# A change to a kernel

A Trainium2 kernel in raw Bass. Each change is traced through the code before it is run; then its result is given, and at the end why.

## The inputs

From the reference program:

~~~python
D_MODEL = 1024
BATCH = 1
SEQ = 512
DEPTH = 1
DEC_BATCH = 1
DEC_SEQ = 32
PAST_LEN = 256
CHUNK = 64
POOL_WIDTH = 512
POOL_GROUPS = 4
POOL_GROUP_DIM = POOL_WIDTH // POOL_GROUPS
POOL_WINDOWS = (2, 4, 8, 16)
POOL_STATE = max(POOL_WINDOWS) - 1
SB_HEADS = 8
SB_HEAD_DIM = 64
SB_WIDTH = SB_HEADS * SB_HEAD_DIM
Q_BLOCK = 128
D_FF = 4 * D_MODEL
PLE_DIM = 256
IN_WIDTH = POOL_WIDTH + 3 * SB_WIDTH + 2 * D_MODEL
EPS = 1e-6
kernel_name = "stickbreak_pool_hybrid_step"
_drawn_inputs = setup_inputs
def setup_inputs(seed: int = 0) -> dict:
    key = jax.random.key(seed)
    ks = jax.random.split(key, 24)
    f32 = jnp.float32
    def nrm(k, shape, scale):
        return jax.random.normal(k, shape, f32) * scale
    return {
        "x_prompt": nrm(ks[0], (BATCH, SEQ, D_MODEL), 1.0),
        "x_sample": nrm(ks[1], (DEC_BATCH, DEC_SEQ, D_MODEL), 1.0),
        "cache_k": nrm(ks[2], (DEPTH, DEC_BATCH, PAST_LEN, SB_HEADS, SB_HEAD_DIM), 1.0),
        "cache_v": nrm(ks[3], (DEPTH, DEC_BATCH, PAST_LEN, SB_HEADS, SB_HEAD_DIM), 1.0),
        "state_pool": nrm(ks[4], (DEPTH, DEC_BATCH, POOL_STATE, POOL_WIDTH), 1.0),
        "p_prompt": nrm(ks[5], (DEPTH, BATCH, SEQ, PLE_DIM), 1.0),
        "p_sample": nrm(ks[6], (DEPTH, DEC_BATCH, DEC_SEQ, PLE_DIM), 1.0),
        "g_mix": 1.0 + nrm(ks[7], (DEPTH, D_MODEL), 0.05),
        "w_in": nrm(ks[8], (DEPTH, D_MODEL, IN_WIDTH), D_MODEL ** -0.5),
        "b_gate": nrm(ks[9], (DEPTH, 2 * D_MODEL), 0.1),
        "w_pool_grp": nrm(ks[10], (DEPTH, POOL_GROUPS, POOL_GROUP_DIM, POOL_GROUP_DIM), POOL_GROUP_DIM ** -0.5),
        "pool_scale": 1.0 + nrm(ks[11], (DEPTH, POOL_WIDTH), 0.1),
        "w_pool_up": nrm(ks[12], (DEPTH, POOL_WIDTH, D_MODEL), POOL_WIDTH ** -0.5),
        "w_sb_up": nrm(ks[13], (DEPTH, SB_WIDTH, D_MODEL), SB_WIDTH ** -0.5),
        "w_out": nrm(ks[14], (DEPTH, D_MODEL, D_MODEL), D_MODEL ** -0.5),
        "g_mlp": 1.0 + nrm(ks[15], (DEPTH, D_MODEL), 0.05),
        "w_up": nrm(ks[16], (DEPTH, D_MODEL, D_FF), D_MODEL ** -0.5),
        "w_down": nrm(ks[17], (DEPTH, D_FF, D_MODEL), D_FF ** -0.5),
        "g_ple": 1.0 + nrm(ks[18], (DEPTH, D_MODEL), 0.05),
        "w_ple_gate": nrm(ks[19], (DEPTH, D_MODEL, D_MODEL), D_MODEL ** -0.5),
        "w_ple_proj": nrm(ks[20], (DEPTH, PLE_DIM, D_MODEL), PLE_DIM ** -0.5),
        "g_final": 1.0 + nrm(ks[21], (D_MODEL,), 0.05),
    }
def setup_inputs(seed=0):
    import zlib
    import numpy as np
    out = dict(_drawn_inputs(seed))
    spreads = {}
    factors = {'b_gate': 2.691, 'g_ple': 23.213}
    for name, (base, spread) in spreads.items():
        noise = np.random.default_rng([zlib.crc32(name.encode()), seed]).standard_normal(out[name].shape)
        drawn = base * np.exp(spread * noise) if base else spread * noise
        out[name] = __import__('jax').numpy.asarray(drawn.astype(out[name].dtype))
    for name, factor in factors.items():
        out[name] = (out[name] * factor).astype(out[name].dtype)
    return out
~~~

## The kernel

This version passes the check below. Parts that the changes do not touch are left out, as marked.

~~~python
from contextlib import ExitStack
import numpy as np
import concourse.bass as bass
from concourse import mybir
ALU = mybir.AluOpType
ACT = mybir.ActivationFunctionType
F32 = mybir.dt.float32
F32R = mybir.dt.float32r
P = 128
D_MODEL = 1024
SEQ = 512
DEC = 32
PAST = 256
TOK = SEQ + DEC
HALF = TOK // 2
HEADS = 8
DH = 64
PAIRS = HEADS * DH // P
GROUPS = 4
WINDOWS = (2, 4, 8, 16)
STATE = max(WINDOWS) - 1
D_FF = 4 * D_MODEL
PLE = 256
EPS = 1e-6
KT = D_MODEL // P
QB = SEQ // P
S1_PER = 8
POOL_SQUARES = KT // 2
T_MIX = PAIRS * S1_PER
T_OUT = T_MIX + KT
T_MLP = T_OUT + KT
CHUNKS = D_FF // D_MODEL
MLP_PER = 2 * KT
T_PLE = T_MLP + CHUNKS * MLP_PER
N_TILES = T_PLE + KT
W_RING = 4
RAW_RING = 2
AHEAD = W_RING - 1
N_GRP = T_MIX
N_VS = N_GRP + GROUPS + KT // 2
N_POOL = [N_GRP + GROUPS + m + (m >= KT // 2) for m in range(KT)]
N_ATT = N_GRP + GROUPS + KT + 1
N_OUT = N_ATT + KT
# ... lines 44 to 55 stand in the diff
ZS = HEADS * DEC
PADW = STATE + SEQ + STATE + DEC
U_PROMPT = STATE
U_STATE = STATE + SEQ
U_SAMPLE = U_STATE + STATE
LOG_EXP = "natural_log_exp_and_others"
SIGMOID = "sigmoid_and_others"
def result_slot(n):
    return n % 4 if n < 4 or n >= N_ATT else n % 2
def taken_by(n):
    return n + 2 if n in (N_STAT1 - 1, N_STAT2 - 1) else n if n in (N_STAT1, N_STAT2) else n + 1
# ... lines 67 to 85 left out
def hybrid_step_kernel(nc, w_tiles, x_t, p_t, ck_t, cv, state_t, w_grp, w_ple, vecs,
                       y_t, k_t, v_t, pool_t):
    ctx = ExitStack()
    with ctx:
# ... lines 90 to 96 left out
        a_hi = sb("a_hi", [P, KT * TOK], F32R)
        a_lo = sb("a_lo", [P, KT * TOK], F32R)
        b_hi = sb("b_hi", [P, KT * TOK], F32R)
        b_lo = sb("b_lo", [P, KT * TOK], F32R)
        xt = sb("xt", [P, KT, TOK])
        gates = sb("gates", [P, 2 * KT, TOK])
        rn = sb("rn", [P, TOK])
        ev = sb("ev", [P, 3, 576])
        upad = sb("upad", [P, GROUPS, PADW])
        ysb = sb("ysb", [P, PAIRS, TOK])
# ... lines 107 to 117 left out
        mean0 = [sb("mean0_hi", [P, TOK], F32R), sb("mean0_lo", [P, TOK], F32R)]
# ... lines 119 to 122 left out
        def halves(ap):
            return ap.rearrange("p (a c) -> p a c", a=2)
        def cols(buf, k, lo=0, hi=TOK):
            return buf[:, k * TOK + lo:k * TOK + hi]
        def result(n):
            s = result_slot(n)
            return psum[:, 2 * s:2 * s + 2, 0:HALF]
        def pair_result(j, i):
            return result(j if isinstance(i, int) and i == 0 else S1_PER + j)
# ... lines 132 to 135 left out
        zs2_ps = psum[0:DEC, 5, 0:ZS]
        os_ps = psum[:, 6, 0:ZS]
        QOF, KOF, VOF, SOF, GOF = 0, TOK, 2 * TOK, 2 * TOK + SEQ, KT * TOK - GROUPS * P
        MOF = SOF + Z_COLS
        assert MOF + TOK <= GOF
# ... lines 141 to 147 stand in the diff
        acc = work[:, 0:TOK]
        var = work[:, TOK:2 * TOK]
        p_raw = gates[:, 0:2, :]
        wp_raw = gates[:, 2:6, 0:SEQ]
        pr_of, wp_of = 0, 2 * TOK
        taken = sem("taken")
# ... lines 154 to 165 left out
        full = sem("full")
# ... lines 167 to 169 left out
        xlo_done = sem("xlo_done")
        pool_own = sem("pool_own")
        sq_done = sem("sq_done")
# ... lines 173 to 184 left out
        kv_out = [sem("k_out"), sem("v_out")]
# ... lines 186 to 197 left out
        y_done = sem("y_done")
# ... lines 199 to 203 left out
        ybhi_done = sem("ybhi_done")
        yblo_done = sem("yblo_done")
        sig_done = sem("sig_done")
        mix_done = sem("mix_done")
        bhi_done = sem("bhi_done")
        blo_done = sem("blo_done")
        res_done = sem("res_done")
# ... lines 211 to 215 left out
        psig_done = sem("psig_done")
        fin_done = sem("fin_done")
        out_done = sem("out_done")
        pool_out = sem("pool_out")
        block = ctx.enter_context(nc.Block())
# ... lines 221 to 228 stand in the diff
                elif n < 2:
                    part = slice(n * D_MODEL // 2, (n + 1) * D_MODEL // 2)
                    sp.dma_start(raw[:, 0, part], w_tiles[0, :, part]).then_inc(half_in[n], 16)
                else:
                    sp.dma_start(raw[:, 1, :], w_tiles[1, :, :]).then_inc(raw_in[1], 16)
            with sp.Fori(1, N_TILES // RAW_RING) as r:
# ... lines 235 to 237 left out
            for k in range(KT):
                sp.wait_ge(fin_done, k + 1)
                sp.dma_start(y_t[k, :, :], xt[:, k, :]).then_inc(out_done, 16)
            sp.wait_ge(out_done, 16 * KT)
        @block.gpsimd
        def _(pool):
# ... lines 244 to 262 left out
            for k in range(POOL_SQUARES):
                x, e = xt[:, k, :], ev[:, 1 + k % 2, 0:TOK]
                pool.wait_ge(x_in[k], 16)
                if k == 0:
                    pool.tensor_tensor(acc, x, x, ALU.mult).then_inc(sq_added, 1)
                else:
                    link(pool.tensor_tensor(e, x, x, ALU.mult))
                    pool.wait_ge(sq_added, k)
                    pool.tensor_tensor(acc, acc, e, ALU.add).then_inc(sq_added, 1)
            def window_sums(g):
                pool.wait_ge(taken, 4 + g * S1_PER)
# ... lines 274 to 285 left out
            def window_mean(g, src):
# ... lines 287 to 289 left out
                pool.tensor_scalar(full_sum, full_sum, 1.0 / w, None, ALU.mult)
                link(pool.tensor_tensor(early, early, invc[:, 0:w], ALU.mult))
                pool.wait_ge(pool_out, 32 * (g + 1))
                pool.tensor_tensor(u[:, U_PROMPT:PADW], mean, u[:, U_PROMPT:PADW], ALU.subtract)\
# ... lines 294 to 299 left out
            for g in range(HEADS):
# ... lines 301 to 304 left out
                if g == HEADS - 2:
                    window_mean(g // 2, sums)
                pool.wait_ge(prob_done, g + 1)
                mask_diagonals(pm_done)
                if g % 2 == 0 and g != HEADS - 2:
                    window_mean(g // 2, sums)
            new = work_s2.rearrange("p (h q) -> p h q", h=HEADS)
            for ready, done in ((sp_done, spm_done), (prob_done, pm_done)):
# ... lines 313 to 318 stand in the diff
            def split(t, i=0, per=0, left=None):
                if left is None:
                    left = results_by(t - W_RING)
                s = t % W_RING
                act.wait_ge(raw_in[t % RAW_RING], 16 * (t // RAW_RING + t % RAW_RING) + i * (16 * per // RAW_RING))
                if left is not None:
                    act.wait_ge(full, left + i * per)
                act.activation(w_hi[:, s, :, :].rearrange("p k c -> p (k c)"), raw[:, t % RAW_RING, :],
                               ACT.Copy).then_inc(whi_done, 1)
            def input_hi(k, g):
                act.activation(cols(a_hi, k), xt[:, k, :], ACT.Copy, scale=g[:, k:k + 1]).then_inc(xhi_done, 1)
            def square(k, n0):
                if k >= 2:
                    act.wait_ge(sq_added, n0 + k - 1)
                act.activation(ev[:, 1 + k % 2, 0:TOK], xt[:, k, :], ACT.Square).then_inc(sq_done, 1)
# ... lines 334 to 337 left out
            def tables(name):
                act.preload_act_table_set(name)
            def half(n, done):
                part = slice(n * D_MODEL // 2, (n + 1) * D_MODEL // 2)
                act.wait_ge(half_in[n], 16)
                act.activation(w_hi[:, 0, :, :].rearrange("p k c -> p (k c)")[:, part], raw[:, 0, part],
                               ACT.Copy).then_inc(done, 1)
            tables(LOG_EXP)
            half(0, half_hi_done)
            act.wait_ge(vec_in, 16)
            for k in range(KT):
                act.wait_ge(x_in[k], 16)
# ... lines 350 to 356 stand in the diff
            for k in range(POOL_SQUARES, KT):
                square(k, 0)
                if k == POOL_SQUARES + 1:
                    split(2)
            act.wait_ge(grp_in, 16)
            act.activation(b_hi[:, GOF:GOF + GROUPS * P], ev[:, 0, 0:GROUPS * P], ACT.Copy).then_inc(ghi_done, 1)
# ... lines 363 to 373 left out
            def stick_hi(hh, i):
                g = 2 * i + hh
                act.wait_ge(spm_done, g * QB + QB)
                act.activation(b_hi[:, SOF:SOF + Z_COLS], work[:, :], ACT.Copy).then_inc(shi_done, 1)
# ... lines 378 to 381 left out
            def prob_hi(hh, i):
                g = 2 * i + hh
                act.wait_ge(pm_done, g * QB + QB)
                act.activation(b_hi[:, SOF:SOF + Z_COLS], work[:, :], ACT.Copy).then_inc(phi_done, 1)
            def mean_hi(g):
                act.wait_ge(mean_done, g + 1)
                out = mean_part(0, g)
                act.activation(out[:, 0:SEQ], upad[:, g, U_PROMPT:U_STATE], ACT.Copy)
                act.activation(out[:, SEQ:TOK], upad[:, g, U_SAMPLE:PADW], ACT.Copy).then_inc(mhi_done, 1)
# ... lines 391 to 393 left out
            def pair(i):
                first = isinstance(i, int) and i == 0
                last = isinstance(i, int) and i == PAIRS - 1
                if not first:
                    split(AHEAD + 0, i, S1_PER, 0)
                act.wait_ge(taken, 1 + i * S1_PER)
                act.activation(b_hi[:, QOF:QOF + TOK], ev[:, 0, 0:TOK], ACT.Copy).then_inc(qkhi_done, 1)
                split(AHEAD + 1, i, S1_PER, 1)
                act.wait_ge(taken, 2 + i * S1_PER)
                act.activation(b_hi[:, KOF:KOF + TOK], ev[:, 1, 0:TOK], ACT.Copy).then_inc(qkhi_done, 1)
                act.dma_start(k_t[i, :, :], ev[:, 1, 0:TOK]).then_inc(kv_out[0], 16)
                if not first:
                    prob(1, i - 1)
                split(AHEAD + 2, i, S1_PER, 2)
                if not first:
                    prob_hi(1, i - 1)
                chain(0, i)
                split(AHEAD + 3, i, S1_PER, 3)
                stick_hi(0, i)
                act.wait_ge(taken, 3 + i * S1_PER)
                act.dma_start(v_t[i, :, :], ev[:, 2, 0:TOK]).then_inc(kv_out[1], 16)
                act.wait_ge(vt_done, i + 1)
                act.activation(b_hi[:, VOF:VOF + SEQ], o_ps, ACT.Copy).then_inc(vhi_done, 1)
                split(AHEAD + 4, i, S1_PER, 4)
                if last:
                    tables(SIGMOID)
                    for m in range(KT):
# ... lines 421 to 438 stand in the diff
            with act.Fori(1, PAIRS - 1) as i:
                pair(i)
            pair(PAIRS - 1)
            def group_hi(g):
                act.wait_ge(full, N_GRP + g + 1)
                act.activation(halves(cols(a_hi, PAIRS + g)), result(N_GRP + g), ACT.Copy,
# ... lines 445 to 458 stand in the diff
            act.activation(work_s2, zs2_ps, ACT.Abs).then_inc(act_own, 1)
            act.wait_ge(act_own, 2 * HEADS + 2)
            act.activation(work_s, work_s, ACT.Exp, scale=-1.0).then_inc(act_own, 1)
            act.activation(work_s2, work_s2, ACT.Exp, scale=-1.0).then_inc(act_own, 1)
# ... lines 463 to 468 stand in the diff
            act.activation(work_s2, zs2_ps, ACT.Exp).then_inc(prob_done, 1)
            tables(SIGMOID)
            act.wait_ge(y_done, HEADS + 2)
            act.activation(av[:, :, SEQ:TOK], ysb[:, :, SEQ:TOK], ACT.Copy).then_inc(ybhi_done, 1)
            act.wait_ge(taken, T_MIX)
            for m in range(KT):
                sigmoid(KT + m)
            for m in range(KT):
                if m % 2 == 0:
# ... lines 478 to 484 stand in the diff
            for m in range(KT):
                split(T_OUT + m + AHEAD)
# ... lines 487 to 492 stand in the diff
                    act.wait_ge(taken, taken_by(N_STAT1))
                    root(2)
                if j % MLP_PER < KT:
                    k = j % MLP_PER
                    act.wait_ge(h_done, c * KT + (j // MLP_PER * KT + k + 1))
                    act.activation(cols(b_hi, k), work[:, (k % 2) * TOK:(k % 2 + 1) * TOK],
                                   ACT.Copy).then_inc(hhi_done, 1)
                elif last:
                    m = j - KT
                    act.wait_ge(taken, N_MLP + c * MLP_PER + j + 1)
                    input_hi(m, g_ple)
                    square(m, 2 * KT)
# ... lines 505 to 508 left out
            for j in range(1, MLP_PER):
                mlp(CHUNKS - 1, j, last=True)
            act.wait_ge(ple_in, 32)
            act.activation(b_hi[:, pr_of:pr_of + 2 * TOK].rearrange("p (k t) -> p k t", k=2), p_raw,
                           ACT.Copy).then_inc(pt_done, 1)
            act.activation(b_hi[:, wp_of:wp_of + 4 * SEQ].rearrange("p (k t) -> p k t", k=4), wp_raw,
                           ACT.Copy).then_inc(pt_done, 1)
            act.wait_ge(taken, taken_by(N_STAT2))
            root(3)
            tables(SIGMOID)
            for m in range(KT):
                if T_PLE + m + AHEAD < N_TILES:
                    split(T_PLE + m + AHEAD)
                act.wait_ge(taken, taken_by(gate_result(m)))
# ... lines 523 to 530 stand in the diff
            for s in kv_out:
                act.wait_ge(s, 16 * PAIRS)
        @block.tensor
        def _(pe):
            def product(out, hi, lo, rhi, rlo, first, last, check=True):
                pe.matmul(out, hi, rhi, start=first, stop=False, skip_group_check=True)
                pe.matmul(out, hi, rlo, start=False, stop=False, skip_group_check=True)
                return pe.matmul(out, lo, rhi, start=False, stop=last, skip_group_check=True)
            def take(n, i=0, per=0):
                before = result_before(n) if isinstance(i, int) and i == 0 else n - 2
                if before is not None:
                    pe.wait_ge(taken, taken_by(before) + i * per)
            def dense(base, s, ks, acts, ready=None, weights_ready=None):
                for q, (k, wk) in enumerate(ks):
                    if ready is not None:
                        pe.wait_ge(*ready(k))
                    if weights_ready is not None and k % (KT // 2) == 0:
                        pe.wait_ge(*weights_ready(k))
                    hi, lo = acts
                    for h in range(2):
                        pe.matmul(base[:, h, :], w_hi[:, s, wk, :], cols(hi, k, h * HALF, (h + 1) * HALF),
                                  start=(q == 0), stop=False, skip_group_check=True)
                    for h in range(2):
                        pe.matmul(base[:, h, :], w_hi[:, s, wk, :], cols(lo, k, h * HALF, (h + 1) * HALF),
                                  start=False, stop=False, skip_group_check=True)
                    for h in range(2):
                        mm = pe.matmul(base[:, h, :], w_lo[:, s, wk, :],
                                       cols(hi, k, h * HALF, (h + 1) * HALF),
                                       start=False, stop=(q == len(ks) - 1), skip_group_check=True)
                return mm
            def weights(t, i=0, per=0):
                pe.wait_ge(wlo_done, t + 1 + i * per)
            ALL = [(k, k) for k in range(KT)]
            A = (a_hi, a_lo)
            B = (b_hi, b_lo)
            def tile(j, i):
                weights(j, i, S1_PER)
                take(j, i, S1_PER)
                dense(pair_result(j, i), j % W_RING, ALL, A).then_inc(full, 1)
# ... lines 570 to 596 left out
            def outputs(hh, i):
# ... lines 598 to 601 left out
                else:
                    pe.wait_ge(y_done, g)
# ... lines 604 to 609 left out
            def v_rows(i):
                pe.wait_ge(taken, 3 + i * S1_PER)
                if not (isinstance(i, int) and i == 0):
                    pe.wait_ge(y_done, 2 * i)
# ... lines 614 to 616 left out
            def group(g):
# ... lines 618 to 627 left out
                mm.then_inc(full, 1)
            def pool_part(m):
# ... lines 630 to 632 left out
                dense(result(n), t % W_RING, [(PAIRS + k, m % 2 * 4 + k) for k in range(4)], A,
                      (lambda k: (taken, N_GRP + 1 + k - PAIRS)) if m == 0 else None).then_inc(full, 1)
            def pair(i):
                first = isinstance(i, int) and i == 0
                if first:
                    dense(result(0), 0, ALL, A, lambda k: (xlo_done, k + 1),
                          lambda k: (half_lo_done, 1) if k < KT // 2 else (wlo_done, 1)).then_inc(full, 1)
# ... lines 640 to 649 left out
                if first:
                    pe.wait_ge(var_done, 1)
                    tile(3, i)
                    pe.wait_ge(taken, 4)
# ... lines 654 to 691 left out
            mm.then_inc(full, 1)
            pool_part(4)
            pool_part(5)
            pe.wait_ge(spm_done, HEADS * QB + 1)
# ... lines 696 to 705 left out
            pe.wait_ge(pm_done, HEADS * QB + 1)
            pe.wait_ge(taken, N_VS + 1)
# ... lines 708 to 717 left out
            for m in range(KT):
# ... lines 719 to 723 left out
                dense(result(n), t % W_RING, [(k, m % 2 * 4 + k) for k in range(4)], A).then_inc(full, 1)
            for m in range(KT):
                t, n = T_OUT + m, N_OUT + m
                weights(t)
                take(n)
                dense(result(n), t % W_RING, ALL, B,
                      (lambda k: (blo_done, k + 1)) if m == 0 else None).then_inc(full, 1)
            def mlp(c, j):
                t, n, up = T_MLP + j, mlp_result(j), j % MLP_PER < KT
                weights(t, c, MLP_PER)
                if isinstance(c, int) and c == 0:
                    take(n)
                else:
                    pe.wait_ge(taken, n - (2 if j == 3 else 3) + c * MLP_PER)
                ready = None
                if isinstance(c, int) and c == 0 and j == 0:
                    ready = lambda k: (xlo_done, KT + k + 1)
                if j == KT:
                    ready = lambda k: (hlo_done, c * KT + (k + 1))
                dense(result(n), t % W_RING, ALL, A if up else B, ready).then_inc(full, 1)
            mlp(0, 0)
            take(N_STAT1)
            pe.wait_ge(sq_added, 2 * KT)
            stats(N_STAT1).then_inc(full, 1)
            with pe.Fori(0, CHUNKS - 1) as c:
                for j in range(1, MLP_PER + 1):
# ... lines 750 to 770 stand in the diff
                                     k == 0, k == 1)
                mm.then_inc(full, 1)
            take(N_STAT3)
            pe.wait_ge(sq_added, 4 * KT)
            stats(N_STAT3).then_inc(full, 1)
        @block.vector
        def _(dve):
# ... lines 778 to 782 left out
            def split(t, i=0, per=0):
                s = t % W_RING
                dve.wait_ge(whi_done, t + 1 + i * per)
                dve.tensor_tensor(w_lo[:, s, :, :].rearrange("p k c -> p (k c)"), raw[:, t % RAW_RING, :],
                                  w_hi[:, s, :, :].rearrange("p k c -> p (k c)"), ALU.subtract).then_inc(wlo_done, 1)
            def input_lo(k, g, n0):
                dve.wait_ge(xhi_done, n0 + k + 1)
                dve.scalar_tensor_tensor(out=cols(a_lo, k), in0=xt[:, k, :], scalar=g[:, k:k + 1],
                                         in1=cols(a_hi, k), op0=ALU.mult, op1=ALU.subtract).then_inc(xlo_done, 1)
            def add_square(k, n0):
                dve.wait_ge(sq_done, n0 - POOL_SQUARES + k + 1)
                e = ev[:, 1 + k % 2, 0:TOK]
                if k == 0:
                    dve.tensor_copy(acc, e).then_inc(sq_added, 1)
                else:
                    dve.wait_ge(sq_added, n0 + k)
                    dve.tensor_tensor(acc, acc, e, ALU.add).then_inc(sq_added, 1)
            def embeddings_lo():
                dve.wait_ge(pt_done, 2)
                dve.tensor_tensor(b_lo[:, pr_of:pr_of + 2 * TOK].rearrange("p (k t) -> p k t", k=2), p_raw,
                                  b_hi[:, pr_of:pr_of + 2 * TOK].rearrange("p (k t) -> p k t", k=2),
                                  ALU.subtract).then_inc(ptlo_done, 1)
                dve.tensor_tensor(b_lo[:, wp_of:wp_of + 4 * SEQ].rearrange("p (k t) -> p k t", k=4), wp_raw,
                                  b_hi[:, wp_of:wp_of + 4 * SEQ].rearrange("p (k t) -> p k t", k=4),
                                  ALU.subtract).then_inc(ptlo_done, 1)
            def inverse_rms(sums, nth, signal):
                dve.tensor_scalar(halves(var), sums, -1.0 / D_MODEL, EPS, ALU.mult, ALU.add).then_inc(signal, 1)
                dve.wait_ge(root_done, nth)
                r, t = ev[:, 1, 0:TOK], ev[:, 2, 0:TOK]
                link(dve.scalar_tensor_tensor(out=t, in0=r, scalar=-0.5, in1=r, op0=ALU.mult, op1=ALU.mult))
                link(dve.tensor_tensor(t, t, var, ALU.mult))
                link(dve.scalar_tensor_tensor(out=rn[:, :], in0=t, scalar=1.5, in1=r, op0=ALU.add, op1=ALU.mult))
            def normed(n, out, i=0, per=0, banks=None):
                dve.wait_ge(full, n + 1 + i * per)
                return dve.tensor_tensor(halves(out), result(n) if banks is None else banks, halves(rn[:, :]), ALU.mult)
            def half(n, hi_done, done):
                part = slice(n * D_MODEL // 2, (n + 1) * D_MODEL // 2)
                dve.wait_ge(hi_done, 1)
                dve.tensor_tensor(w_lo[:, 0, :, :].rearrange("p k c -> p (k c)")[:, part], raw[:, 0, part],
                                  w_hi[:, 0, :, :].rearrange("p k c -> p (k c)")[:, part],
                                  ALU.subtract).then_inc(done, 1)
            half(0, half_hi_done, half_lo_done)
            dve.wait_ge(vec_in, 16)
            for k in range(KT):
# ... lines 827 to 833 stand in the diff
                if k == POOL_SQUARES + 1:
                    split(2)
            dve.wait_ge(ghi_done, 1)
            dve.tensor_tensor(b_lo[:, GOF:GOF + GROUPS * P], ev[:, 0, 0:GROUPS * P],
                              b_hi[:, GOF:GOF + GROUPS * P], ALU.subtract).then_inc(glo_done, 1)
# ... lines 839 to 841 left out
            def stick(hh, i):
                g = 2 * i + hh
                dve.wait_ge(ln_done, g + 1)
                dve.scalar_tensor_tensor(out=work[:, :], in0=z_ps, scalar=0.0, in1=work[:, :],
                                         op0=ALU.max, op1=ALU.add).then_inc(sp_done, 1)
            def stick_lo(hh, i):
                dve.wait_ge(shi_done, 2 * i + hh + 1)
                dve.tensor_tensor(b_lo[:, SOF:SOF + Z_COLS], work[:, :], b_hi[:, SOF:SOF + Z_COLS],
                                  ALU.subtract).then_inc(slo_done, 1)
            def prob_lo(hh, i):
                dve.wait_ge(phi_done, 2 * i + hh + 1)
                dve.tensor_tensor(b_lo[:, SOF:SOF + Z_COLS], work[:, :], b_hi[:, SOF:SOF + Z_COLS],
                                  ALU.subtract).then_inc(plo_done, 1)
            def head_out(hh, i):
                r = slice(DH * hh, DH * hh + DH)
                dve.wait_ge(o_done, 2 * i + hh + 1)
                dve.tensor_copy(ysb[r, i, 0:SEQ], o_ps[r, :]).then_inc(y_done, 1)
            def gate(jj, i):
                j = 4 + jj
                dve.wait_ge(full, j + 1 + i * S1_PER)
                dve.tensor_tensor(halves(gates[:, 4 * i + jj, :]), pair_result(j, i), halves(rn[:, :]), ALU.mult)\
                   .then_inc(taken, 1)
            def mean_lo(g):
                dve.wait_ge(mhi_done, g + 1)
                hi, lo = mean_part(0, g), mean_part(1, g)
                dve.tensor_tensor(lo[:, 0:SEQ], upad[:, g, U_PROMPT:U_STATE], hi[:, 0:SEQ], ALU.subtract)
                dve.tensor_tensor(lo[:, SEQ:TOK], upad[:, g, U_SAMPLE:PADW], hi[:, SEQ:TOK], ALU.subtract)\
                   .then_inc(mlo_done, 1)
            def group_lo(g):
                dve.wait_ge(ghi_done, g + 2)
                dve.scalar_tensor_tensor(out=halves(cols(a_lo, PAIRS + g)), in0=result(N_GRP + g),
                                         scalar=pscale[:, g:g + 1], in1=halves(cols(a_hi, PAIRS + g)),
                                         op0=ALU.mult, op1=ALU.subtract).then_inc(taken, 1)
            def pair(i):
                first = isinstance(i, int) and i == 0
                last = isinstance(i, int) and i == PAIRS - 1
                q, k, v = (ev[:, n, 0:TOK] for n in range(3))
                if not first:
                    split(AHEAD + 0, i, S1_PER)
                dve.wait_ge(full, 1 + i * S1_PER)
                dve.scalar_tensor_tensor(out=halves(q), in0=pair_result(0, i), scalar=DH ** -0.5, in1=halves(rn[:, :]),
                                         op0=ALU.mult, op1=ALU.mult).then_inc(taken, 1)
                dve.wait_ge(taken, 1 + i * S1_PER)
                for h in range(2):
                    r = slice(DH * h, DH * (h + 1))
                    dve.tensor_copy(qbd[r, i, DEC * h:DEC * (h + 1)], q[r, SEQ:TOK])
# ... lines 888 to 895 stand in the diff
                dve.tensor_copy(kst[:, i, :], k[:, SEQ:TOK])
# ... lines 897 to 904 stand in the diff
                normed(2, v, i, S1_PER, pair_result(2, i)).then_inc(taken, 1)
                dve.wait_ge(taken, 3 + i * S1_PER)
                dve.tensor_copy(vst[:, i, :], v[:, SEQ:TOK])
                if not first:
                    head_out(1, i - 1)
                    stick(0, i)
                    split(AHEAD + 3, i, S1_PER)
                dve.wait_ge(full, 4 + i * S1_PER)
                u = upad[:, i, :]
                dve.tensor_tensor(u[:, U_PROMPT:U_PROMPT + HALF], pair_result(3, i)[:, 0, :], rn[:, 0:HALF], ALU.mult)
                dve.tensor_tensor(u[:, U_PROMPT + HALF:U_STATE], pair_result(3, i)[:, 1, 0:SEQ - HALF],
                                  rn[:, HALF:SEQ], ALU.mult)
# ... lines 917 to 922 stand in the diff
                dve.wait_ge(vhi_done, i + 1)
                dve.tensor_tensor(b_lo[:, VOF:VOF + SEQ], o_ps, b_hi[:, VOF:VOF + SEQ], ALU.subtract)\
                   .then_inc(vlo_done, 1)
                split(AHEAD + 4, i, S1_PER)
                gate(0, i)
                split(AHEAD + 5, i, S1_PER)
                if last:
                    dve.wait_ge(mean_done, GROUPS)
                gate(1, i)
# ... lines 932 to 951 stand in the diff
            pair(PAIRS - 1)
            ah = a_hi[:, 0:PAIRS * TOK].rearrange("p (k t) -> p k t", k=PAIRS)
            al = a_lo[:, 0:PAIRS * TOK].rearrange("p (k t) -> p k t", k=PAIRS)
            def heads_lo(nth, c):
                dve.wait_ge(ybhi_done, nth)
                dve.tensor_tensor(al[:, :, c], ysb[:, :, c], ah[:, :, c], ALU.subtract).then_inc(yblo_done, 1)
            def gated(n, g, nth):
                dve.wait_ge(sig_done, nth)
                dve.wait_ge(full, n + 1)
                dve.tensor_tensor(halves(gates[:, g, :]), result(n), halves(gates[:, g, :]), ALU.mult)\
# ... lines 962 to 967 stand in the diff
            split(T_MIX + 1 + AHEAD)
            prob_lo(1, PAIRS - 1)
            gated(N_POOL[2], 2, 3)
# ... lines 971 to 977 stand in the diff
            dve.scalar_tensor_tensor(out=work_s, in0=zs_ps, scalar=0.0, in1=work_s, op0=ALU.max, op1=ALU.add)
# ... lines 979 to 984 stand in the diff
            for h in range(2):
                r = slice(DH * h, DH * (h + 1))
                o = os_ps.rearrange("p (k q) -> p k q", k=PAIRS)
                dve.tensor_copy(ysb[r, :, SEQ:TOK], o[r, :, DEC * h:DEC * (h + 1)]).then_inc(y_done, 1)
# ... lines 989 to 1004 stand in the diff
            for m in range(KT):
                split(T_OUT + m + AHEAD)
                add_residual(N_OUT + m, m)
                input_lo(m, g_mlp, KT)
                add_square(m, KT)
            def mlp(c, j, last=False):
                split(T_MLP + j + AHEAD, c, MLP_PER)
                n = mlp_result(j)
                if isinstance(c, int) and c == 0 and j == 0:
                    dve.wait_ge(full, N_STAT1 + 1)
                    inverse_rms(result(N_STAT1), 2, taken)
                if j % MLP_PER < KT:
# ... lines 1017 to 1020 left out
                    normed(n, h, c, MLP_PER).then_inc(taken, 1)
                    dve.wait_ge(taken, taken_by(n) + c * MLP_PER)
                    dve.scalar_tensor_tensor(out=h, in0=h, scalar=0.0, in1=h, op0=ALU.max, op1=ALU.mult)\
                       .then_inc(h_done, 1)
                    dve.wait_ge(hhi_done, c * KT + (nth + 1))
                    dve.tensor_tensor(cols(b_lo, k), h, cols(b_hi, k), ALU.subtract).then_inc(hlo_done, 1)
                else:
                    m = j - KT
                    add_residual(n, m, c, MLP_PER)
                    if last:
                        input_lo(m, g_ple, 2 * KT)
                        add_square(m, 2 * KT)
            mlp(0, 0)
            with dve.Fori(0, CHUNKS - 1) as c:
                for j in range(1, MLP_PER + 1):
                    mlp(c, j)
            for j in range(1, MLP_PER):
                mlp(CHUNKS - 1, j, last=True)
# ... lines 1039 to 1056 stand in the diff
                dve.scalar_tensor_tensor(out=xt[:, m, :], in0=xt[:, m, :], scalar=g_fin[:, m:m + 1],
                                         in1=rn[:, :], op0=ALU.mult, op1=ALU.mult).then_inc(fin_done, 1)
_SHAPES = [("y_t", (KT, P, TOK)), ("k_t", (PAIRS, P, TOK)), ("v_t", (PAIRS, P, TOK)),
           ("pool_t", (2, P, GROUPS, STATE))]
def kernel(x_prompt, x_sample, cache_k, cache_v, state_pool, p_prompt, p_sample,
# ... lines 1062 to 1116 left out
~~~

## The check

Each version is built for the chip and then run in the instruction-level simulator with its race detector on. The run must end, and the outputs must be finite and agree with the reference within bounds. A version can fail by a data race, a semaphore race, a deadlock, NaN or inf, wrong values, a read of memory that it has not written, or a refusal by the build. The simulator fills memory that was never written with NaN and refuses most reads of bytes that still belong to an earlier tile.

## Change 1, to the kernel above

~~~diff
--- before.py
+++ after.py
@@ -44,12 +44,13 @@
 N_STAT1 = N_OUT + KT + 1
 N_MLP = N_STAT1
 N_STAT2 = N_MLP + CHUNKS * MLP_PER + 1
-N_PLE = N_STAT2
-N_STAT3 = N_PLE + 2 * KT
+N_STAT3 = N_STAT2 + 2 * KT
 def mlp_result(j):
     return N_MLP + j if j else N_STAT1 - 1
 def gate_result(m):
-    return N_PLE + 2 * m if m else N_STAT2 - 1
+    return N_STAT2 + 2 * m - 1
+def ple_result(m):
+    return N_STAT2 + 2 * m + 2 - (m == KT - 1)
 Z_OFF = (0, 512, 1024, 896)
 Z_LEN = tuple(SEQ - P * b for b in range(QB))
 Z_COLS = sum(Z_LEN)
@@ -141,7 +142,7 @@
         gates_flat = gates[:, :, :].rearrange("p k t -> p (k t)")
         window = [gates_flat[:, 2 * KT * TOK - n * PADW:][:, 0:PADW] for n in (1, 2)]
         def mean_part(part, g):
-            return mean0[part][:, :] if g == 0 else (b_hi, b_lo)[part][:, (QOF, KOF, MOF)[g - 1]:][:, 0:TOK]
+            return mean0[part][:, :] if g == 0 else (b_hi, b_lo)[part][:, (MOF, QOF, KOF)[g - 1]:][:, 0:TOK]
         work_s = work[:, 0:2 * ZS]
         work_s2 = work[0:DEC, 2 * ZS:3 * ZS]
         vsn = work[0:DEC, 3 * ZS:3 * ZS + HEADS * DH]
@@ -221,8 +222,8 @@
         N_CONST = STATE + 1 + 5
         @block.sync
         def _(sp):
-            first = (("w", 0), ("x", 0), ("x", 1), ("w", 1), ("x", 2), ("x", 3), ("x", 4), ("w", 2), ("x", 5),
-                     ("x", 6), ("x", 7))
+            first = (("w", 0), ("x", 0), ("x", 1), ("w", 1), ("x", 2), ("x", 3), ("x", 4), ("x", 5), ("x", 6),
+                     ("w", 2), ("x", 7))
             for what, n in first:
                 if what == "x":
                     sp.dma_start(xt[:, n, :], x_t[n, :, :]).then_inc(x_in[n], 16)
@@ -313,6 +314,10 @@
                 pool.wait_ge(ready, HEADS + 1)
                 pool.affine_select(out=new, in_=new, compare_op=ALU.is_gt, fill=0.0,
                                    base=0, pattern=[[0, HEADS], [1, DEC]], channel_multiplier=-1).then_inc(done, 1)
+            for m in range(KT):
+                pool.wait_ge(taken, N_ATT + m + 1)
+                pool.tensor_tensor(gates[:, m, :], gates[:, m, :], gates[:, KT + m, :], ALU.add)\
+                    .then_inc(mix_done, 1)
         @block.scalar
         def _(act):
             act.dma_start(vec[:, :], vecs).then_inc(vec_in, 16)
@@ -350,7 +355,7 @@
                 input_hi(k, g_mix)
                 if k == 1:
                     half(1, whi_done)
-                if k == 4:
+                if k == 6:
                     split(1)
             act.dma_start(ev[:, 0, 0:GROUPS * P], w_grp).then_inc(grp_in, 16)
             act.dma_start(upad[:, :, U_STATE:U_SAMPLE], state_t).then_inc(state_in, 16)
@@ -421,18 +426,18 @@
                         sigmoid(m)
                     tables(LOG_EXP)
                     mean_hi(0)
+                    mean_hi(1)
                 split(AHEAD + 5, i, S1_PER, 5)
                 prob(0, i)
                 split(AHEAD + 6, i, S1_PER, 6)
                 prob_hi(0, i)
                 chain(1, i)
-                split(AHEAD + 7, i, S1_PER, 7)
-                if last:
-                    mean_hi(1)
-                stick_hi(1, i)
                 if last:
                     mean_hi(2)
                     mean_hi(3)
+                split(AHEAD + 7, i, S1_PER, 7)
+                if not last:
+                    stick_hi(1, i)
             pair(0)
             act.dma_start(ckt[:, :, :], ck_t).then_inc(past_in, 16)
             act.dma_start(cvn[:, :, :], cv).then_inc(past_in, 16)
@@ -445,14 +450,12 @@
                                scale=pscale[:, g:g + 1]).then_inc(ghi_done, 1)
             for g in range(GROUPS):
                 group_hi(g)
+            stick_hi(1, PAIRS - 1)
             split(T_MIX + AHEAD)
             split(T_MIX + 1 + AHEAD)
             prob(1, PAIRS - 1)
             prob_hi(1, PAIRS - 1)
             split(T_MIX + 2 + AHEAD)
-            act.wait_ge(y_done, HEADS)
-            av = a_hi[:, 0:PAIRS * TOK].rearrange("p (k t) -> p k t", k=PAIRS)
-            act.activation(av[:, :, 0:SEQ], ysb[:, :, 0:SEQ], ACT.Copy).then_inc(ybhi_done, 1)
             act.wait_ge(z_done, HEADS + 1)
             act.wait_ge(plo_done, HEADS)
             act.activation(work_s, zs_ps, ACT.Abs).then_inc(act_own, 1)
@@ -463,6 +466,9 @@
             act.wait_ge(act_own, 2 * HEADS + 4)
             act.activation(work_s, work_s, ACT.Ln, bias=1.0).then_inc(act_own, 1)
             act.activation(work_s2, work_s2, ACT.Ln, bias=1.0).then_inc(ln_done, 1)
+            act.wait_ge(y_done, HEADS)
+            av = a_hi[:, 0:PAIRS * TOK].rearrange("p (k t) -> p k t", k=PAIRS)
+            act.activation(av[:, :, 0:SEQ], ysb[:, :, 0:SEQ], ACT.Copy).then_inc(ybhi_done, 1)
             split(T_MIX + 3 + AHEAD)
             act.wait_ge(c_done, HEADS + 1)
             act.activation(work_s, zs_ps, ACT.Exp).then_inc(act_own, 1)
@@ -478,7 +484,6 @@
                     split(T_MIX + KT // 2 + m // 2 + AHEAD)
                 act.wait_ge(mix_done, m + 1)
                 act.activation(cols(b_hi, m), gates[:, m, :], ACT.Copy).then_inc(bhi_done, 1)
-            tables(LOG_EXP)
             act.wait_ge(blo_done, KT)
             act.dma_start(p_raw, p_t).then_inc(ple_in, 16)
             act.dma_start(wp_raw, w_ple).then_inc(ple_in, 16)
@@ -487,6 +492,8 @@
                 act.wait_ge(taken, N_OUT + m + 1)
                 input_hi(m, g_mlp)
                 square(m, KT)
+                if m == 3:
+                    tables(LOG_EXP)
             def mlp(c, j, last=False):
                 split(T_MLP + j + AHEAD, c, MLP_PER, mlp_result(j - 1) + 1 if j else None)
                 if isinstance(c, int) and c == 0 and j == 0:
@@ -523,8 +530,11 @@
                 act.activation(gates[:, KT + m, :], gates[:, KT + m, :], ACT.Sigmoid).then_inc(psig_done, 1)
                 if m == KT - 1:
                     tables(LOG_EXP)
-                act.wait_ge(res_done, m + 1)
-                square(m, 3 * KT)
+                if m > 0:
+                    act.wait_ge(res_done, m)
+                    square(m - 1, 3 * KT)
+            act.wait_ge(res_done, KT)
+            square(KT - 1, 3 * KT)
             act.wait_ge(taken, taken_by(N_STAT3))
             root(4)
             act.wait_ge(pool_out, 32)
@@ -750,21 +760,24 @@
                     mlp(c, j)
             for j in range(1, MLP_PER):
                 mlp(CHUNKS - 1, j)
-            for m in range(KT):
-                t, n = T_PLE + m, gate_result(m)
-                weights(t)
-                take(n)
-                dense(result(n), t % W_RING, ALL, A,
-                      (lambda k: (xlo_done, 2 * KT + k + 1)) if m == 0 else None).then_inc(full, 1)
+            for m in range(KT + 1):
+                if m < KT:
+                    t, n = T_PLE + m, gate_result(m)
+                    weights(t)
+                    take(n)
+                    dense(result(n), t % W_RING, ALL, A,
+                          (lambda k: (xlo_done, 2 * KT + k + 1)) if m == 0 else None).then_inc(full, 1)
                 if m == 0:
                     take(N_STAT2)
                     pe.wait_ge(sq_added, 3 * KT)
                     stats(N_STAT2).then_inc(full, 1)
+                    continue
+                if m == 1:
                     pe.wait_ge(ptlo_done, 2)
-                n = N_PLE + 2 * m + 1
+                n = ple_result(m - 1)
                 take(n)
                 for k in range(PLE // P):
-                    wsl = slice(wp_of + k * D_MODEL + m * P, wp_of + k * D_MODEL + (m + 1) * P)
+                    wsl = slice(wp_of + k * D_MODEL + (m - 1) * P, wp_of + k * D_MODEL + m * P)
                     for h in range(2):
                         c = slice(pr_of + k * TOK + h * HALF, pr_of + k * TOK + (h + 1) * HALF)
                         mm = product(result(n)[:, h, :], b_hi[:, wsl], b_lo[:, wsl], b_hi[:, c], b_lo[:, c],
@@ -827,7 +840,7 @@
                 input_lo(k, g_mix, 0)
                 if k == 1:
                     half(1, whi_done, wlo_done)
-                if k == 4:
+                if k == 6:
                     split(1)
             for k in range(POOL_SQUARES, KT):
                 add_square(k, 0)
@@ -888,8 +901,8 @@
                 dve.wait_ge(qkhi_done, 2 * i + 1)
                 dve.tensor_tensor(b_lo[:, QOF:QOF + TOK], q, b_hi[:, QOF:QOF + TOK], ALU.subtract)\
                    .then_inc(qklo_done, 1)
-                split(AHEAD + 1, i, S1_PER)
                 if not first:
+                    split(AHEAD + 1, i, S1_PER)
                     dve.wait_ge(kv_out[0], 16 * i)
                 normed(1, k, i, S1_PER, pair_result(1, i)).then_inc(taken, 1)
                 dve.wait_ge(taken, 2 + i * S1_PER)
@@ -897,8 +910,8 @@
                 dve.wait_ge(qkhi_done, 2 * i + 2)
                 dve.tensor_tensor(b_lo[:, KOF:KOF + TOK], k, b_hi[:, KOF:KOF + TOK], ALU.subtract)\
                    .then_inc(qklo_done, 1)
-                split(AHEAD + 2, i, S1_PER)
                 if not first:
+                    split(AHEAD + 2, i, S1_PER)
                     prob_lo(1, i - 1)
                 if not first:
                     dve.wait_ge(kv_out[1], 16 * i)
@@ -917,6 +930,8 @@
                 dve.tensor_tensor(u[:, U_SAMPLE:PADW], pair_result(3, i)[:, 1, SEQ - HALF:HALF],
                                   rn[:, SEQ:TOK], ALU.mult).then_inc(taken, 1)
                 if first:
+                    split(AHEAD + 1)
+                    split(AHEAD + 2)
                     stick(0, i)
                     split(AHEAD + 3)
                 stick_lo(0, i)
@@ -932,20 +947,18 @@
                 split(AHEAD + 6, i, S1_PER)
                 if last:
                     mean_lo(0)
+                    mean_lo(1)
                 prob_lo(0, i)
                 gate(2, i)
                 head_out(0, i)
-                split(AHEAD + 7, i, S1_PER)
                 stick(1, i)
-                if last:
-                    mean_lo(1)
-                stick_lo(1, i)
-                gate(3, i)
                 if last:
                     mean_lo(2)
                     mean_lo(3)
-                    for s in kv_out:
-                        dve.wait_ge(s, 16 * PAIRS)
+                split(AHEAD + 7, i, S1_PER)
+                gate(3, i)
+                if not last:
+                    stick_lo(1, i)
             pair(0)
             with dve.Fori(1, PAIRS - 1) as i:
                 pair(i)
@@ -962,6 +975,7 @@
                    .then_inc(taken, 1)
             for g in range(GROUPS):
                 group_lo(g)
+            stick_lo(1, PAIRS - 1)
             split(T_MIX + AHEAD)
             gated(N_POOL[0], 0, 1)
             gated(N_POOL[1], 1, 2)
@@ -971,7 +985,6 @@
             gated(N_POOL[3], 3, 4)
             split(T_MIX + 2 + AHEAD)
             head_out(1, PAIRS - 1)
-            heads_lo(1, slice(0, SEQ))
             dve.wait_ge(full, N_VS + 1)
             dve.tensor_copy(vsn, psum[0:DEC, 2 * result_slot(N_VS), :]).then_inc(taken, 1)
             dve.wait_ge(ln_done, HEADS + 1)
@@ -979,6 +992,7 @@
             dve.scalar_tensor_tensor(out=work_s2, in0=zs2_ps, scalar=0.0, in1=work_s2,
                                      op0=ALU.max, op1=ALU.add).then_inc(sp_done, 1)
             gated(N_POOL[4], 4, 5)
+            heads_lo(1, slice(0, SEQ))
             gated(N_POOL[5], 5, 6)
             split(T_MIX + 3 + AHEAD)
             dve.wait_ge(o_done, HEADS + 1)
@@ -989,16 +1003,17 @@
             heads_lo(2, slice(SEQ, TOK))
             gated(N_POOL[6], 6, 7)
             gated(N_POOL[7], 7, 8)
+            def mix_lo(m):
+                dve.wait_ge(bhi_done, m + 1)
+                dve.tensor_tensor(cols(b_lo, m), gates[:, m, :], cols(b_hi, m), ALU.subtract)\
+                   .then_inc(blo_done, 1)
             for m in range(KT):
                 if m % 2 == 0:
                     split(T_MIX + KT // 2 + m // 2 + AHEAD)
                 gated(N_ATT + m, KT + m, KT + m + 1)
-                dve.wait_ge(taken, N_ATT + m + 1)
-                dve.tensor_tensor(gates[:, m, :], gates[:, m, :], gates[:, KT + m, :], ALU.add)\
-                   .then_inc(mix_done, 1)
-                dve.wait_ge(bhi_done, m + 1)
-                dve.tensor_tensor(cols(b_lo, m), gates[:, m, :], cols(b_hi, m), ALU.subtract)\
-                   .then_inc(blo_done, 1)
+                if m:
+                    mix_lo(m - 1)
+            mix_lo(KT - 1)
             def add_residual(n, m, i=0, per=0):
                 dve.wait_ge(full, n + 1 + i * per)
                 dve.tensor_tensor(halves(xt[:, m, :]), result(n), halves(xt[:, m, :]), ALU.add).then_inc(taken, 1)
@@ -1039,18 +1054,19 @@
             embeddings_lo()
             dve.wait_ge(full, N_STAT2 + 1)
             inverse_rms(result(N_STAT2), 3, taken)
-            for m in range(KT):
-                n, s = gate_result(m), gates[:, KT + m, :]
-                if T_PLE + m + AHEAD < N_TILES:
-                    split(T_PLE + m + AHEAD)
-                normed(n, s).then_inc(taken, 1)
-                n = N_PLE + 2 * m + 1
-                dve.wait_ge(psig_done, m + 1)
-                dve.wait_ge(full, n + 1)
-                dve.tensor_tensor(halves(s), result(n), halves(s), ALU.mult).then_inc(taken, 1)
-                dve.wait_ge(taken, n + 1)
-                dve.tensor_tensor(xt[:, m, :], xt[:, m, :], s, ALU.add).then_inc(res_done, 1)
-                add_square(m, 3 * KT)
+            for m in range(KT + 1):
+                if m < KT:
+                    if T_PLE + m + AHEAD < N_TILES:
+                        split(T_PLE + m + AHEAD)
+                    normed(gate_result(m), gates[:, KT + m, :]).then_inc(taken, 1)
+                if m > 0:
+                    n, s = ple_result(m - 1), gates[:, KT + m - 1, :]
+                    dve.wait_ge(psig_done, m)
+                    dve.wait_ge(full, n + 1)
+                    dve.tensor_tensor(halves(s), result(n), halves(s), ALU.mult).then_inc(taken, 1)
+                    dve.wait_ge(taken, n + 1)
+                    dve.tensor_tensor(xt[:, m - 1, :], xt[:, m - 1, :], s, ALU.add).then_inc(res_done, 1)
+                    add_square(m - 1, 3 * KT)
             dve.wait_ge(full, N_STAT3 + 1)
             inverse_rms(result(N_STAT3), 4, taken)
             for m in range(KT):
~~~

### Trace

1. Hunks in order.
 - Result numbering: `N_STAT3 = N_STAT2 + 2 * KT`, a new `gate_result`, a new `ple_result`.
 - `mean_part` offsets become (MOF, QOF, KOF) in `b_hi`/`b_lo`.
 - The sync prologue moves ("w", 2) later.
 - `mix_done` adds move from DVE to Pool, on `gates`.
 - ACT `split(1)` moves to k == 6.
 - ACT `pair`: `mean_hi` is reordered; `stick_hi(1, ...)` of the last pair moves behind `group_hi`.
 - The prompt `ybhi` copy moves behind the sample Ln.
 - `tables(LOG_EXP)` moves to m == 3.
 - The ACT PLE squares lag by one.
 - The PE PLE loop becomes KT+1 trips.
 - DVE: splits move in pair 0; `mean_lo` and `stick_lo` are reordered; the `kv_out` waits of the last pair go; `heads_lo(1)`, `mix_lo` and the PLE loop are skewed.

2. Numbering, with N = N_STAT2. Gate m is N+2m-1: -1, +1, +3, ..., +13. `ple_result` gives +2, +4, ..., +14, and for m = 7, 16-1 = +15. N itself is the statistic and N_STAT3 = N+16, so all numbers are distinct and complete. DVE takes the stat first (taken = N), then gate 0 (N+1), gate 1 (N+2), ple 0 (N+3), gate 2 (N+4), ..., gate 7 (N+14), ple 6 (N+15), ple 7 (N+16). `taken_by` gives N+1 for N-1, N for the stat and n+1 elsewhere, which agrees with that. PE issues in number order as well. `result_before` is left out.

3. Could the skewed PLE loop wait in a circle? At m = 1 DVE norms gate 1, then needs `psig_done` 1. ACT gives that at its m = 0, which has no square now. ACT at m = 1 does sigmoid 1, waits `res_done` 1 and squares 0; DVE adds residual 0, then waits for that square. The last trip has only `ple_result(7)`; ACT's tail does `res_done` KT and `square(KT - 1)`. Closed by `if m > 0:` on both sides.

4. Offsets of the means. Z_COLS = 512+384+256+128 = 1280, SOF = 1088+512 = 1600, MOF = 2880, and MOF+544 = 3424 is below GOF = 3840. Mean 1 at MOF overlaps neither stick columns (1600..2880) nor values (1088..1600). Means 2 and 3 overwrite Q and K. ACT writes them after `chain(1, i)` and DVE after `stick(1, i)`, whose wait is `ln_done`. The body of `chain` is left out, but Ln consumes the scores, so the reads of Q and K for head 7 lie behind it.

5. Can ACT wait for a mean too early? Pool makes means 0, 1 and 2 at g = 0, 2 and 4. At g = 6 `window_mean` comes before `pool.wait_ge(prob_done, g + 1)`, so mean 3 does not need the probabilities of head 6. DVE's `mean_done` wait for GROUPS is kept before `gate(1, i)`. No cycle is visible there.

6. Does moving the last `stick_hi` behind `group_hi` block PE? ACT now waits for `full` N_GRP+4 first, so PE must run the groups before anything that waits on `slo_done` 8. PE's lines there (654 to 691) are left out, so this rests open and does not decide.

7. Pair 0 on DVE. Splits 4 and 5 now follow the wait for `full` 4. Tile 3 needs wlo 4, not 5, so PE can reach `full` 4. ACT's splits 4 and 5 wait on `full` and on raw slots freed by earlier lo splits; ACT's split 6 needs raw slot 0 after wlo 5, which DVE issues before it waits for `stick(0, i)`. No circle in the printed lines. The prologue move is matched: ACT and DVE both do `split(1)` after k = 6.

8. Pool mix. `pool.wait_ge(taken, N_ATT + m + 1)` covers both DVE products, gates m and KT+m; both operands are SBUF, so Pool may read them. `bhi_done` waits on `mix_done`, and `mix_lo` waits on `bhi_done`, so Pool's write reaches DVE through ACT. The later `p_raw` load into gates waits for `blo_done` KT. Closed.

9. Prompt heads. ACT now waits `y_done` HEADS after the Ln; DVE issues `head_out(1, PAIRS - 1)` ahead of its own `ln_done` wait, and `heads_lo(1)` comes after that. No cycle there.

10. The removed block: `for s in kv_out: dve.wait_ge(s, 16 * PAIRS)`. The semaphores belong to `act.dma_start(k_t[i, :, :], ev[:, 1, 0:TOK])` and the v one from `ev[:, 2, 0:TOK]`. Each gains 16 per pair, so pair 3's stores are finished only at 64. The remaining DVE waits are `kv_out[0], 16 * i` and `kv_out[1], 16 * i`, at most 48 at i = 3. These cover pairs 0 to 2 only.

11. Who writes `ev[:, 1]` and `ev[:, 2]` next? In the output phase ACT runs `square(m, KT)`: m = 0 writes `ev[:, 1, 0:TOK]` and m = 1 writes `ev[:, 2, 0:TOK]`. For k < 2 `square` waits for nothing, and the loop waits only for `taken`, N_OUT+m+1. Is the store ordered before it some other way?
 - The DMA was issued earlier from the same ACT queue, but issue is not completion. The Trainium skill's DMA page says the completion semaphore is the ordering an author has.
 - The `taken`, `blo_done` and `mix_done` chains come from engines, and none of them waits on `kv_out` at 64.
 - The one printed wait at 64 is the closing `act.wait_ge(s, 16 * PAIRS)`, after `root(4)`, far behind the squares.
 - Before the change the DVE wait stood ahead of `group_lo`, whose `taken` increments lead to the squares, so it did order them.

12. The same span holds further writers, such as `inverse_rms` with `t = ev[:, 2, 0:TOK]`, but the squares come first. So ACT's write to `ev[:, 1]` can meet pair 3's store of k_t still reading, with nothing in the printed code between them. In simulated time the store probably ended long before, so values would likely come out right; a detector that asks for an ordering still objects.

13. Weighing. The numbering, skew and Pool adds close. The PE order of the last stick against the groups is unseen and could only be a deadlock. The lost `kv_out` wait leaves a write-after-read on `ev[:, 1]` and `ev[:, 2]` against the last pair's output DMAs on every schedule. The forecast is a data race, reported where `square(0, KT)` overwrites `ev[:, 1]`.

Verdict before the run: it fails with a data race (chance of passing: 17 in 100).

### Result

The version failed with a data race.

~~~text
RaceCondition: Single-core race (core 0)
WRITE(ev) without proper synchronization with prior op READ(ev) that updates k_out to 64, but this WRITE only waited on k_out >= 48. The prior op is SDMA packets on HWDGE queue of Activation (qActDynamicHW) engines 0,1,2,3,4,5,6,7,8,9,10,11,12,13,14,15 (#11 on engine 0).
Prior Instruction I-548 : ACT DMACopy out=[dt.float32@k_t_set+208896:[[544, 128], [1, 544]]] in=[dt.float32@ev_set+576:[[1728, 128], [1, 544]]] queue=qActDynamicHW mode=Copy oob_is_err=True cce_op=AluOpType.bypass single_packet=False ant_dge_precooked=True  update:S[k_out]+=16
Current Instruction I-704 : ACT Activation out=[dt.float32@ev_set+576:[[1728, 128], [1, 544]]] in=[dt.float32@xt_set:[[4352, 128], [1, 544]], 0, 1, 0] func=ActivationFunctionType.Square  update:S[sq_done]++1
~~~

## Trying a fix

Step 11 found this: I-548 is the last `k_t` store, bringing `k_out` to 64, and I-704 is `square(0, KT)`, covered only to 48. `square(1, KT)` meets `v_out` likewise. ACT needs both waits at `16 * PAIRS` before these squares; the attention phase can stay free of them.

~~~diff
--- before.py
+++ after.py
@@ -488,4 +488,6 @@
             act.dma_start(p_raw, p_t).then_inc(ple_in, 16)
             act.dma_start(wp_raw, w_ple).then_inc(ple_in, 16)
+            for s in kv_out:
+                act.wait_ge(s, 16 * PAIRS)
             for m in range(KT):
                 split(T_OUT + m + AHEAD)
~~~

ACT itself now waits for 64 on both semaphores before its first output-phase square, and later DVE writes to `ev[:, 2]` follow through `sq_done` and `root_done`. Four stores of 16 make exactly 64, all issued earlier on ACT, and none needs later work, so no circle arises. The remaining risk is a fault in the skewed PLE loop, which this stop hid; its numbers and its waits on `sq_added`, `res_done` and `taken` agree on recount. Chance of passing: 88 in 100.

The patched version passed the check.

The run confirms that both waits order the squares after the stores; the patched version was not run on a chip. It cures the fault and keeps the DVE wait removed. "ACT needs both waits" is too narrow: the original wait stood on DVE and served. Placed before the loop, the waits also hold `split(T_OUT + m + AHEAD)` at m = 0; they could stand directly before the first two squares. The closing waits are now redundant.

## Why change 1 failed

The deciding rule is on the Trainium skill's DMA page: a DMA's full completion count is what shows it has finished; issue from the same ACT queue is not. Before the change, the DVE wait at 64 stood ahead of `group_lo` and reached the squares through `taken`. On a chip nothing orders the overwrite behind the read either, so a late store could send squares out as keys; many phases lie between, so harm is possible but unlikely (not run).

The trace in hindsight. The forecast was right. Steps 10 and 11 decided it, and step 11 also names what protected the original kernel.

One detail of step 11 is wrong: the output loop does not wait only for `taken`, since its `split` also waits on `raw_in` and may wait on `full`. Neither brings `k_out` to 64, so the conclusion stands.

Step 6 rested on left-out PE lines; the patched version keeps that `stick_hi` order and passes, which settles the doubt for the simulator. Steps 2 and 4 leaned on the unprinted `result_before` and `chain`; the pass likewise covers them there. Step 12's claim that values would likely come out right was a guess, not run.

To carry over. When a change removes a wait on an output DMA's semaphore, find the next write by any compute engine to that DMA's source buffer and check that a wait for the last trip's full count still comes before it, on that engine or on one that it follows through other semaphores; a per-trip wait of 16 * i stops one store short.
